# A change to a kernel

A Trainium2 kernel in Tile for eight cores. Each change is traced through the code before it is run; then its result is given, and at the end why.

## The inputs

From the reference program:

~~~python
D_MODEL = 1024
BATCH = 1
SEQ = 512
DEPTH = 1
D_ATTN = 512
HEAD_DIM = 64
N_ATTN_HEADS = D_ATTN // HEAD_DIM
D_CONV = D_MODEL - D_ATTN
N_CONV_GROUPS = D_CONV // 64
CONV_WIDTH = 3
Q_BLOCK = 128
D_IN_PROJ = 3 * D_ATTN + 3 * D_CONV
N_GROUPS = 4
EXPERTS_PER_GROUP = 8
N_EXPERTS = N_GROUPS * EXPERTS_PER_GROUP
TOP_K_IN_GROUP = 2
D_EXPERT = 256
DEEPNORM_ALPHA = (2.0 * DEPTH) ** 0.25
DEEPNORM_BETA = (8.0 * DEPTH) ** -0.25
N_ADA = 6
LN_EPS = 1e-5
kernel_name = "hybrid_stickbreak_shortconv_hmoe_deepnorm_adaln"
_drawn_inputs = setup_float32
def setup_float32(seed: int = 0) -> dict:
    key = jax.random.key(0)
    ks = jax.random.split(key, 20)
    f32 = jnp.float32
    d = D_MODEL
    x = jax.random.normal(ks[0], (BATCH, SEQ, d), f32)
    c = jax.random.normal(ks[1], (BATCH, d), f32)
    w_ada = jax.random.normal(ks[2], (DEPTH, d, N_ADA * d), f32) * (0.1 * d ** -0.5)
    ada_noise = 0.01 * jax.random.normal(ks[3], (DEPTH, N_ADA, d), f32)
    gate_bias = jnp.array([0.0, 0.0, 1.0, 0.0, 0.0, 1.0], f32)[None, :, None]
    b_ada = (ada_noise + gate_bias).reshape(DEPTH, N_ADA * d)
    w_in = jax.random.normal(ks[4], (DEPTH, d, D_IN_PROJ), f32) * d ** -0.5
    conv_w = jax.random.normal(ks[5], (DEPTH, CONV_WIDTH, D_CONV), f32) * CONV_WIDTH ** -0.5
    w_out = jax.random.normal(ks[6], (DEPTH, d, d), f32) * (d ** -0.5 * DEEPNORM_BETA)
    ln1_g = 1.0 + 0.01 * jax.random.normal(ks[7], (DEPTH, d), f32)
    ln1_b = 0.01 * jax.random.normal(ks[8], (DEPTH, d), f32)
    w_router_group = jax.random.normal(ks[9], (DEPTH, d, N_GROUPS), f32) * d ** -0.5
    b_router_group = 0.01 * jax.random.normal(ks[10], (DEPTH, N_GROUPS), f32)
    w_router_expert = jax.random.normal(ks[11], (DEPTH, d, N_EXPERTS), f32) * d ** -0.5
    b_router_expert = 0.01 * jax.random.normal(ks[12], (DEPTH, N_EXPERTS), f32)
    w_gate = jax.random.normal(ks[13], (DEPTH, N_EXPERTS, d, D_EXPERT), f32) * d ** -0.5
    w_up = jax.random.normal(ks[14], (DEPTH, N_EXPERTS, d, D_EXPERT), f32) * d ** -0.5
    w_down = jax.random.normal(ks[15], (DEPTH, N_EXPERTS, D_EXPERT, d), f32) \
        * (D_EXPERT ** -0.5 * DEEPNORM_BETA)
    ln2_g = 1.0 + 0.01 * jax.random.normal(ks[16], (DEPTH, d), f32)
    ln2_b = 0.01 * jax.random.normal(ks[17], (DEPTH, d), f32)
    return {"x": x, "c": c, "w_ada": w_ada, "b_ada": b_ada, "w_in": w_in,
            "conv_w": conv_w, "w_out": w_out, "ln1_g": ln1_g, "ln1_b": ln1_b,
            "w_router_group": w_router_group, "b_router_group": b_router_group,
            "w_router_expert": w_router_expert, "b_router_expert": b_router_expert,
            "w_gate": w_gate, "w_up": w_up, "w_down": w_down,
            "ln2_g": ln2_g, "ln2_b": ln2_b}
def setup_float32(seed=0):
    import zlib
    import numpy as np
    out = dict(_drawn_inputs(seed))
    spreads = {}
    factors = {'ln1_g': 4.21,
     'ln1_b': 4.394,
     'b_router_group': 8.0,
     'b_router_expert': 7.73,
     'ln2_g': 5.714,
     'ln2_b': 5.744}
    for name, (base, spread) in spreads.items():
        noise = np.random.default_rng([zlib.crc32(name.encode()), seed]).standard_normal(out[name].shape)
        drawn = base * np.exp(spread * noise) if base else spread * noise
        out[name] = __import__('jax').numpy.asarray(drawn.astype(out[name].dtype))
    for name, factor in factors.items():
        out[name] = (out[name] * factor).astype(out[name].dtype)
    return out
def setup_inputs():
    return {k: jnp.asarray(v).astype(jnp.bfloat16) for k, v in setup_float32(0).items()}
~~~

## The kernel

This version passes the check below.

~~~python
import concourse.bass as bass
from concourse import mybir
ACT = mybir.ActivationFunctionType
ALU = mybir.AluOpType
AX = mybir.AxisListType
ENG = mybir.EngineType
BF = mybir.dt.bfloat16
F32 = mybir.dt.float32
I32 = mybir.dt.int32
U32 = mybir.dt.uint32
GROUPS = [list(range(8))]
ALPHA = 2.0 ** 0.25
EPS = 1e-5
SCALE = 64 ** -0.5
NEG = -1e30
def input_shard_spec():
    e8 = ("core_a", "core_b", "hbm")
    return {
        "w_ada": (None, e8, None),
        "c": (None, e8),
        "conv_w": (None, None, e8),
        "w_router_group": (None, e8, None),
        "w_router_expert": (None, e8, None),
        "w_gate": (None, e8, None, None),
        "w_up": (None, e8, None, None),
        "w_down": (None, e8, None, None),
    }
def kernel(tc, ins, outs):
    nc = tc.nc
    out = outs[0][0]
    with tc.sbuf_pool(name="sb", bufs=1) as sb, tc.psum_pool(name="ps", bufs=1) as pp:
        with tc.manual_schedule(engines={ENG.PE, ENG.DVE, ENG.Activation, ENG.SP}):
            _body(tc, nc, ins, out, sb, pp)
def _body(tc, nc, ins, out, sb, pp):
    def T(name, shape, dt=F32, tag=None):
        return sb.tile(shape, dt, name=name, tag=tag or name)
    def P(bank, name, shape, dt=F32):
        return pp.tile(shape, dt, name=name, tag="b%d" % bank)
    def coll(dst, sems=1):
        return tc.collective(replica_groups=GROUPS, shared_outs=[dst], sems=sems)
    def send(cc, dst, src, k=0, **kw):
        inc = cc.remote_dma_broadcast_einops(dst, src, remote_sem=cc.sems[k], **kw)
        cc.wait_inc(cc.sems[k], inc, acquire=[dst])
    mm = nc.tensor.matmul
    tr = nc.tensor.transpose
    V, A, G = nc.vector, nc.scalar, nc.gpsimd
    sync_dep = mybir.DependencyInfo(mybir.DependencyClass.Sync, mybir.DependencyReason.DATA)
    chain = []
    def load(dst, src, depth=4):
        d = nc.sync.dma_start(out=dst, in_=src)
        if depth and len(chain) >= depth:
            tc.add_manual_dep(d.ins, chain[-depth].ins.name, sync_dep, reason="load pacing")
        chain.append(d)
        return d
    dum = T("dum", [128, 1])
    G.memset(dum[:], 0.0)
    A.activation(dum[:], dum[:], ACT.Sigmoid)
    ccol = T("ccol", [128, 1], BF)
    nc.sync.dma_start(out=ccol[:], in_=ins["c"].rearrange("o p -> p o"))
    wada1 = T("wada1", [128, 2048], BF)
    nc.sync.dma_start(out=wada1[:], in_=ins["w_ada"][0, :, 0:2048])
    brow = T("brow", [48, 128], BF)
    nc.sync.dma_start(out=brow[:], in_=ins["b_ada"].rearrange("o (n p) -> (o n) p", p=128))
    ap1 = T("ap1", [128, 34])
    ap1b = ap1[:].bitcast(BF)
    nc.sync.dma_start(out=ap1b[:, 32:64], in_=ins["w_router_expert"][0])
    nc.sync.dma_start(out=ap1b[:, 64:68], in_=ins["w_router_group"][0])
    xa = T("xa", [128, 4, 1024], BF)
    xv = ins["x"][0].rearrange("(a p) d -> p a d", p=128)
    for a in range(4):
        nc.scalar.dma_start(out=xa[:, a], in_=xv[:, a])
    pid = nc.sync.partition_id()
    win = T("win", [128, 8, 6, 64], BF)
    winv = ins["w_in"][0].rearrange("(k p) (s c) -> p k s c", p=128, s=6)
    lrow = T("lrow", [32, 128], BF)
    cwt = T("cwt", [128, 3], BF)
    rb = T("rb", [1, 36], BF)
    small = [(lrow[8 * n:8 * n + 8, :], ins[nm].rearrange("o (n p) -> (o n) p", p=128)) for n, nm in enumerate(("ln1_g", "ln1_b", "ln2_g", "ln2_b"))]
    small += [(cwt[64:128, :], ins["conv_w"].rearrange("o k c -> c (o k)")),
              (rb[:, 0:32], ins["b_router_expert"][:, :]), (rb[:, 32:36], ins["b_router_group"][:, :])]
    small = small[4:5] + small[0:4] + small[5:7]
    for s, ws in enumerate((0, 1, 2, 4, 3, 5)):
        nc.sync.dma_start(out=win[:, :, s, :], in_=winv[:, :, ws, bass.ds(pid * 64, 64)])
        if s >= 3:
            nc.sync.dma_start(out=small[s - 3][0], in_=small[s - 3][1])
    wada2 = T("wada2", [128, 4096], BF)
    for n in range(4):
        load(wada2[:, n * 1024:(n + 1) * 1024], ins["w_ada"][0, :, 2048 + n * 1024:2048 + (n + 1) * 1024])
        nc.sync.dma_start(out=small[3 + n][0], in_=small[3 + n][1])
    xo = T("xo", [128, 512], BF)
    for h in range(2):
        load(xo[h * 64:(h + 1) * 64, :], ins["x"][0, bass.ds(pid * 64, 64), h * 512:(h + 1) * 512])
    wout = T("wout", [128, 8, 1024], BF)
    wov = ins["w_out"][0].rearrange("(s k p) n -> s p k n", s=2, p=64)
    for k in range(4):
        for s in range(2):
            load(wout[s * 64:(s + 1) * 64, 2 * k:2 * k + 2], wov[s, :, 2 * k:2 * k + 2])
    wg = T("wg", [128, 4, 8, 256], BF)
    wu = T("wu", [128, 4, 8, 256], BF)
    wd = T("wd", [128, 4, 2, 1024], BF)
    for e in range(4):
        for t, nm in ((wg, "w_gate"), (wu, "w_up")):
            for hh in range(2):
                load(t[:, e, 4 * hh:4 * hh + 4], ins[nm][0, e].rearrange("(k p) f -> p k f", p=128)[:, 4 * hh:4 * hh + 4])
    for hf in range(2):
        for e in range(4):
            load(wd[:, e, :, hf * 512:(hf + 1) * 512], ins["w_down"][0, e].rearrange("(f p) n -> p f n", p=128)[:, :, hf * 512:(hf + 1) * 512])
    idb = T("idb", [128, 128], BF)
    G.memset(idb[:], 1.0)
    G.affine_select(out=idb[:], in_=idb[:], pattern=[[-1, 128]], compare_op=ALU.is_equal, fill=0.0, base=0, channel_multiplier=1)
    negm = T("negm", [128, 128], BF)
    G.memset(negm[:], 0.0)
    G.affine_select(out=negm[:], in_=negm[:], pattern=[[-1, 128]], compare_op=ALU.is_gt, fill=-1e9, base=0, channel_multiplier=1)
    tri = T("tri", [128, 128], BF)
    G.memset(tri[:], 1.0)
    G.affine_select(out=tri[:], in_=tri[:], pattern=[[1, 128]], compare_op=ALU.is_gt, fill=0.0, base=0, channel_multiplier=-1)
    ones = T("ones", [128, 128], BF)
    G.memset(ones[:], 1.0)
    onef = T("onef", [128, 64])
    G.memset(onef[:], 1.0)
    mhalf = T("mhalf", [128, 1])
    G.memset(mhalf[:], -0.5)
    iota32 = T("iota32", [64, 32])
    G.iota(iota32[:], pattern=[[1, 32]], base=0, channel_multiplier=0, allow_small_or_imprecise_dtypes=True)
    iota64 = T("iota64", [128, 64])
    G.iota(iota64[:], pattern=[[1, 64]], base=1, channel_multiplier=0, allow_small_or_imprecise_dtypes=True)
    ip = T("ip", [128, 1], I32)
    G.iota(ip[:], pattern=[[0, 1]], base=0, channel_multiplier=1)
    selv = T("selv", [128, 2, 32])
    G.iota(selv[:], pattern=[[-16, 2], [1, 32]], base=0, channel_multiplier=0, allow_small_or_imprecise_dtypes=True)
    lg = T("lg", [64, 40])
    G.memset(lg[:, 36:40], NEG)
    u = T("u", [128, 514], BF)
    G.memset(u[64:128, 0:2], 0.0)
    pr = []
    for i in range(4):
        L = (i + 1) * 128
        t = T("pr%d" % i, [128, L + 1])
        G.memset(t[:, L:L + 1], 1.0)
        pr.append(t)
    idf2 = T("idf2", [128, 256])
    idf = idf2[:, 0:128]
    V.tensor_copy(idf2[:, 0:128], idb[:])
    V.tensor_copy(idf2[:, 128:256], idb[:])
    ipm = T("ipm", [128, 1], I32)
    V.tensor_scalar(ipm[:], ip[:], 15, None, ALU.bitwise_and)
    sel = T("sel", [128, 2, 32], BF)
    V.tensor_scalar(sel[:], selv[:], ipm[:], None, ALU.is_equal)
    csg = T("csg", [128, 1])
    A.activation(csg[:], ccol[:], ACT.Sigmoid)
    cs = T("cs", [128, 1], BF)
    V.tensor_tensor(out=cs[:], in0=ccol[:], in1=csg[:], op=ALU.mult)
    ag1 = T("ag1", [128, 8, 34])
    with coll(ag1[:]) as cc:
        pa1 = P(7, "pa1", [128, 16])
        for n in range(16):
            mm(pa1[:, n:n + 1], lhsT=wada1[:, n * 128:(n + 1) * 128], rhs=cs[:], start=True, stop=True)
        V.tensor_copy(ap1[:, 0:16], pa1[:])
        pbc = P(6, "pbc", [128, 48], BF)
        tr(pbc[:], brow[:], idb[0:48, 0:48])
        bcol = T("bcol", [128, 48])
        V.tensor_copy(bcol[:], pbc[:])
        send(cc, ag1[:], ap1[:], repeat="R p f -> S p R f")
    xT = [P(q, "xT%d" % q, [128, 2, 512], BF) for q in range(4)]
    for a in range(4):
        for k in range(8):
            tr(xT[k // 2][:, k % 2, a * 128:(a + 1) * 128], xa[:, a, k * 128:(k + 1) * 128], idb[:])
    ad1 = T("ad1", [128, 16])
    V.tensor_reduce(out=ad1[:], in_=ag1[:, :, 0:16].rearrange("p r n -> p n r"), axis=AX.X, op=ALU.add)
    V.tensor_tensor(out=ad1[:], in0=ad1[:], in1=bcol[:, 0:16], op=ALU.add)
    sc1 = T("sc1", [128, 8])
    V.tensor_scalar(sc1[:], ad1[:, 8:16], 1.0, None, ALU.add)
    hT = T("hT", [128, 8, 512], BF)
    for k in range(8):
        src = xT[k // 2][:, k % 2, :]
        if k in (0, 2, 4, 5, 7):
            V.tensor_scalar(hT[:, k], src, sc1[:, k:k + 1], ad1[:, k:k + 1], ALU.mult, ALU.add)
        else:
            A.activation(hT[:, k], src, ACT.Identity, bias=ad1[:, k:k + 1], scale=sc1[:, k:k + 1])
    cat = T("cat", [128, 512], BF)
    catG = T("catG", [128, 8, 64], BF)
    ag2 = T("ag2", [128, 8, 32])
    ap2 = T("ap2", [128, 32])
    pm = [P(4 + m, "pm%d" % m, [128, 512]) for m in range(3)]
    def proj(m, ks):
        for k in ks:
            mm(pm[m][:], lhsT=win[:, k, 2 * m:2 * m + 2, :].rearrange("p s c -> p (s c)"), rhs=hT[:, k], start=(k == 0), stop=(k == 7))
    proj(0, range(8))
    qT = T("qT", [64, 512], BF)
    kT = T("kT", [64, 512], BF)
    A.copy(qT[:], pm[0][0:64, :])
    V.tensor_copy(kT[:], pm[0][64:128, :])
    proj(1, range(4))
    z = {}
    for i in (3, 2, 1, 0):
        L = (i + 1) * 128
        t = P(i, "z%d" % i, [128, L])
        mm(t[:], lhsT=qT[:, i * 128:(i + 1) * 128], rhs=kT[:, 0:L], start=True, stop=False, skip_group_check=True)
        mm(t[:, i * 128:L], lhsT=idb[:], rhs=negm[:], start=False, stop=True, skip_group_check=True)
        z[i] = t
    proj(1, range(4, 8))
    proj(2, range(8))
    st, sg, at = {}, {}, {}
    for i in (3, 2, 1, 0):
        L = (i + 1) * 128
        st[i] = T("st%d" % i, [128, L])
        sg[i] = T("sg%d" % i, [128, L])
        at[i] = T("at%d" % i, [128, L], BF)
        A.activation(st[i][:], z[i][:], ACT.Sigmoid, scale=-SCALE)
    for i in (3, 2, 1, 0):
        A.activation(sg[i][:], z[i][:], ACT.Sigmoid, scale=SCALE)
    vc = T("vc", [128, 512], BF)
    A.copy(vc[:], pm[1][:])
    cb = T("cb", [128, 512])
    A.copy(cb[64:128], pm[2][0:64, :])
    def scan(i):
        L = (i + 1) * 128
        V.tensor_tensor_scan(pr[i][:, 0:L][:, ::-1], st[i][:, ::-1], onef[:, 0:1].to_broadcast([128, L]), 1.0, ALU.mult, ALU.mult)
    def amul(i, e):
        e.tensor_tensor(out=at[i][:], in0=sg[i][:], in1=pr[i][:, 1:(i + 1) * 128 + 1], op=ALU.mult)
    scan(3)
    amul(3, G)
    scan(2)
    amul(2, G)
    scan(1)
    scan(0)
    amul(1, V)
    pv = P(7, "pv", [128, 4, 64], BF)
    for j in range(4):
        tr(pv[:, j], vc[0:64, j * 128:(j + 1) * 128], idb[0:64, 0:64])
    v = T("v", [128, 4, 64], BF)
    amul(0, V)
    V.tensor_copy(v[:], pv[:])
    V.tensor_tensor(out=u[64:128, 2:514], in0=pm[2][64:128, :], in1=vc[64:128, :], op=ALU.mult)
    cwf = T("cwf", [128, 3])
    G.tensor_copy(cwf[64:128], cwt[64:128])
    dg = T("dg", [128, 3, 64], BF)
    for k in range(3):
        G.tensor_scalar(dg[64:128, k], idb[64:128, 64:128], cwf[64:128, k:k + 1], None, ALU.mult)
    po = P(5, "po", [64, 512])
    def attn(i):
        pt = P(i, "pt%d" % i, [128, i + 1, 128], BF)
        for j in range(i + 1):
            tr(pt[:, j], at[i][:, j * 128:(j + 1) * 128], idb[:])
        aT = T("aT%d" % i, [128, i + 1, 128], BF)
        A.copy(aT[:], pt[:])
        return aT
    def av(i, aT):
        for j in range(i + 1):
            mm(po[:, i * 128:(i + 1) * 128], lhsT=v[:, j], rhs=aT[:, j], start=(j == 0), stop=(j == i))
    with coll(ag2[:]) as cc:
        pa2 = P(6, "pa2", [128, 32])
        a3 = attn(3)
        a2 = attn(2)
        a1 = attn(1)
        a0 = attn(0)
        for n in range(32):
            mm(pa2[:, n:n + 1], lhsT=wada2[:, n * 128:(n + 1) * 128], rhs=cs[:], start=True, stop=True)
        V.tensor_copy(ap2[:], pa2[:])
        send(cc, ag2[:], ap2[:], repeat="R p f -> S p R f")
    with coll(catG[:]) as cc:
        av(3, a3)
        av(2, a2)
        pcv = P(4, "pcv", [128, 512])
        for k in range(3):
            mm(pcv[64:128], lhsT=dg[64:128, k], rhs=u[64:128, k:k + 512], start=(k == 0), stop=(k == 2))
        V.tensor_tensor(out=cat[64:128], in0=pcv[64:128], in1=cb[64:128], op=ALU.mult)
        av(1, a1)
        av(0, a0)
        A.copy(cat[0:64], po[:])
        send(cc, catG[:], cat[:], rearrange="R p (S t) -> S p R t")
    plc = P(7, "plc", [128, 32], BF)
    tr(plc[:], lrow[:], idb[0:32, 0:32])
    lcol = T("lcol", [128, 32])
    V.tensor_copy(lcol[:], plc[:])
    ad2 = T("ad2", [128, 32])
    V.tensor_reduce(out=ad2[:], in_=ag2[:].rearrange("p r n -> p n r"), axis=AX.X, op=ALU.add)
    V.tensor_tensor(out=ad2[:], in0=ad2[:], in1=bcol[:, 16:48], op=ALU.add)
    cols = T("cols", [128, 4, 8])
    V.tensor_copy(cols[:, 0], ad2[:, 0:8])
    V.tensor_copy(cols[:, 1], ad2[:, 24:32])
    V.tensor_scalar(cols[:, 2:4].rearrange("p a b -> p (a b)"), lcol[:, 0:16], ALPHA, None, ALU.mult)
    chi = T("chi", [128, 6, 8], BF)
    V.tensor_copy(chi[:, 0:4], cols[:])
    V.tensor_copy(chi[:, 4:6].rearrange("p a b -> p (a b)"), lcol[:, 16:32])
    clo = T("clo", [128, 4, 8], BF)
    V.tensor_tensor(out=clo[:], in0=cols[:], in1=chi[:, 0:4], op=ALU.subtract)
    def row(w, bank, eng, np_=2):
        m, nb_ = 128 // np_, 8 // np_
        r = P(bank, "prow%d" % w, [128, nb_ * 128])
        for j in range(nb_):
            for h in range(np_):
                o = r[h * m:(h + 1) * m, j * 128:(j + 1) * 128]
                n = h * nb_ + j
                tp = (0, h * m)
                mm(o, lhsT=chi[:, w, n:n + 1].to_broadcast([128, m]), rhs=idb[:], start=True, stop=(w >= 4), tile_position=tp)
                if w < 4:
                    mm(o, lhsT=clo[:, w, n:n + 1].to_broadcast([128, m]), rhs=idb[:], start=False, stop=True, tile_position=tp)
        t = T("row%d" % w, [128, nb_ * 128])
        (A.copy if eng is A else V.tensor_copy)(t[:], r[:])
        return t
    gate1r = row(0, 0, A)
    gb = T("gb", [128, 2, 8])
    V.scalar_tensor_tensor(gb[:, 0], ad2[:, 16:24], 1.0, lcol[:, 0:8], ALU.add, ALU.mult)
    V.scalar_tensor_tensor(gb[:, 1], ad2[:, 16:24], 1.0, lcol[:, 8:16], ALU.add, ALU.mult)
    V.tensor_tensor(out=gb[:, 1], in0=gb[:, 1], in1=ad2[:, 8:16], op=ALU.add)
    ng2 = T("ng2", [128, 8])
    V.tensor_scalar(ng2[:], gb[:, 0], -1.0, None, ALU.mult)
    wrf = T("wrf", [128, 8, 36])
    V.tensor_copy(wrf[:], ag1[:].bitcast(BF)[:, :, 32:68])
    wrg = T("wrg", [128, 8, 36])
    V.tensor_tensor(out=wrg[:], in0=wrf[:], in1=ng2[:].unsqueeze(2).to_broadcast([128, 8, 36]), op=ALU.mult)
    rbf = T("rbf", [1, 36])
    V.tensor_copy(rbf[:], rb[:])
    def rstd(mv, nm):
        rs = T("rs" + nm, [128, 1])
        ve = T("ve" + nm, [128, 1])
        V.tensor_scalar(ve[:], mv[:, 1:2], EPS, None, ALU.add)
        G.tensor_tensor(out=rs[:], in0=ve[:], in1=mhalf[:], op=ALU.pow)
        return rs
    H = T("H", [128, 8, 512], BF)
    nb = T("nb", [128, 512], BF)
    with coll(H[:]) as cc:
        pmx = [P(4 + c, "pmx%d" % c, [128, 256]) for c in range(2)]
        for k in range(8):
            for c in range(2):
                for h in range(2):
                    mm(pmx[c][h * 64:(h + 1) * 64], lhsT=catG[:, k], rhs=wout[:, k, h * 512 + c * 256:h * 512 + (c + 1) * 256], start=(k == 0), stop=(k == 7))
        pbi = P(1, "pbi", [64, 36])
        mm(pbi[:], lhsT=onef[0:1, 0:64], rhs=rbf[:], start=True, stop=False)
        for n in range(8):
            mm(pbi[:], lhsT=gb[:, 1, n:n + 1].to_broadcast([128, 64]), rhs=wrf[:, n], start=False, stop=(n == 7))
        pcw = P(2, "pcw", [64, 36])
        for n in range(8):
            mm(pcw[:], lhsT=onef[:], rhs=wrg[:, n], start=(n == 0), stop=(n == 7))
        bib = T("bib", [64, 36])
        A.copy(bib[:], pbi[:])
        cwb = T("cwb", [64, 36])
        A.copy(cwb[:], pcw[:])
        y1 = T("y1", [128, 512])
        st61 = T("st61", [128, 2, 6])
        pnT = P(6, "pnT", [128, 4, 128])
        for c in range(2):
            cs_ = slice(c * 256, (c + 1) * 256)
            V.tensor_tensor(out=y1[:, cs_], in0=pmx[c][:], in1=gate1r[:, cs_], op=ALU.mult)
            V.scalar_tensor_tensor(y1[:, cs_], xo[:, cs_], ALPHA, y1[:, cs_], ALU.mult, ALU.add)
            V.bn_stats(st61[:, c], y1[:, cs_])
        for j in range(2):
            tr(pnT[:, j], y1[:, j * 128:(j + 1) * 128], idf)
        pst = P(3, "pst1", [128, 24])
        sf = st61[:].rearrange("p c s -> p (c s)")
        mm(pst[:, 0:12], lhsT=idf, rhs=sf, start=True, stop=True)
        mm(pst[:, 12:24], lhsT=idf2[:, 64:192], rhs=sf, start=True, stop=True)
        for j in range(2, 4):
            tr(pnT[:, j], y1[:, j * 128:(j + 1) * 128], idf)
        nT = T("nT", [128, 4, 128])
        A.copy(nT[:], pnT[:])
        mv1 = T("mv1", [128, 2])
        V.bn_aggr(mv1[:], pst[:])
        rs1 = rstd(mv1, "1")
        V.tensor_scalar(nb[:], y1[:], mv1[:, 0:1], rs1[:], ALU.subtract, ALU.mult)
        send(cc, H[:], nb[:], repeat="R (q p) f -> S (R p) q f", sizes={"p": 16})
    cw = T("cw", [128, 4, 4])
    comb = T("comb", [64, 32])
    with coll(cw[:]) as cc:
        plg = P(7, "plg", [64, 36])
        for h in range(2):
            for j in range(4):
                mm(plg[:], lhsT=nT[:, j, h * 64:(h + 1) * 64], rhs=wrg[:, h * 4 + j], start=(h == 0 and j == 0), stop=(h == 1 and j == 3))
        t1 = T("t1", [64, 36])
        V.scalar_tensor_tensor(t1[:], cwb[:], mv1[0:64, 0:1], plg[:], ALU.mult, ALU.subtract)
        V.scalar_tensor_tensor(lg[:, 0:36], t1[:], rs1[0:64], bib[:], ALU.mult, ALU.add)
        gm = T("gm", [64, 8])
        V.max(gm[:], lg[:, 32:40])
        gi = T("gi", [64, 8], U32)
        V.max_index(gi[:], gm[:], lg[:, 32:40])
        sn = T("sn", [64, 4])
        A.activation(sn[:], lg[:, 32:36], ACT.Sigmoid, bias=gm[:, 0:1], scale=-1.0)
        pen = T("pen", [64, 4])
        V.tensor_scalar(pen[:], iota32[:, 0:4], gi[:, 0:1], NEG, ALU.not_equal, ALU.mult)
        elm = T("elm", [64, 4, 8])
        V.tensor_tensor(out=elm[:], in0=lg[:, 0:32].rearrange("p (g e) -> p g e", g=4), in1=pen[:].unsqueeze(2).to_broadcast([64, 4, 8]), op=ALU.add)
        elf = elm[:].rearrange("p g e -> p (g e)")
        tm = T("tm", [64, 8])
        V.max(tm[:], elf)
        dd = T("dd", [64, 2])
        V.tensor_tensor(out=dd[:], in0=tm[:, 0:2], in1=tm[:, 0:2][:, ::-1], op=ALU.subtract)
        sp = T("sp", [64, 2])
        A.activation(sp[:], dd[:], ACT.Sigmoid)
        V.reciprocal(sn[:], sn[:])
        ti = T("ti", [64, 8], U32)
        V.max_index(ti[:], tm[:], elf)
        gs = T("gs", [64, 1])
        V.tensor_reduce(out=gs[:], in_=sn[:], axis=AX.X, op=ALU.add)
        V.tensor_scalar(gs[:], gs[:], -4.0, None, ALU.add)
        V.reciprocal(gs[:], gs[:])
        w2 = T("w2", [64, 2])
        V.tensor_scalar(w2[:], sp[:], gs[:], None, ALU.mult)
        c0 = T("c0", [64, 32])
        V.scalar_tensor_tensor(c0[:], iota32[:], ti[:, 0:1], w2[:, 0:1].to_broadcast([64, 32]), ALU.is_equal, ALU.mult)
        c1 = T("c1", [64, 32])
        V.scalar_tensor_tensor(c1[:], iota32[:], ti[:, 1:2], w2[:, 1:2].to_broadcast([64, 32]), ALU.is_equal, ALU.mult)
        V.tensor_tensor(out=comb[:], in0=c0[:], in1=c1[:], op=ALU.add)
        send(cc, cw[:], comb[:], rearrange="R (a p) (S e) -> S (R p) a e", sizes={"p": 16, "e": 4})
    g1r = row(2, 3, A)
    b1r = row(3, 5, A)
    g2r = row(4, 0, A, np_=4)
    b2r = row(5, 3, A, np_=4)
    gate2r = T("gate2r", [128, 2, 512])
    for h in range(2):
        r = P(1 + h, "prg%d" % h, [128, 512])
        for j in range(4):
            o = r[:, j * 128:(j + 1) * 128]
            n = h * 4 + j
            mm(o, lhsT=chi[:, 1, n:n + 1].to_broadcast([128, 128]), rhs=idb[:], start=True, stop=False)
            mm(o, lhsT=clo[:, 1, n:n + 1].to_broadcast([128, 128]), rhs=idb[:], start=False, stop=True)
        A.copy(gate2r[:, h], r[:])
    nbias = T("nbias", [128, 1])
    V.scalar_tensor_tensor(nbias[:], mv1[:, 0:1], -1.0, rs1[:], ALU.mult, ALU.mult)
    n1 = T("n1", [128, 512])
    A.activation(n1[:], y1[:], ACT.Identity, bias=nbias[:], scale=rs1[:])
    yr = T("yr", [128, 2, 4, 512], BF)
    yp = T("yp", [128, 2, 4, 512], BF, tag="hT")
    with tc.collective(replica_groups=GROUPS, shared_outs=[yr[:]], sems=3) as cc:
        mk = T("mk", [128, 4, 4], BF)
        V.tensor_scalar(mk[:].rearrange("p a e -> p (a e)"), cw[:].rearrange("p a e -> p (a e)"), 0.0, None, ALU.not_equal)
        ppos = P(7, "ppos", [128, 4, 4])
        mm(ppos[:], lhsT=tri[:], rhs=mk[:], start=True, stop=False, skip_group_check=True)
        for a in range(3):
            for b in range(a + 1, 4):
                mm(ppos[:, b], lhsT=ones[:], rhs=mk[:, a], start=False, stop=(a == 2), skip_group_check=True)
        posm = T("posm", [128, 4, 4])
        V.scalar_tensor_tensor(posm[:], ppos[:], 1.0, mk[:], ALU.add, ALU.mult)
        oh = T("oh", [128, 4, 4, 64], BF)
        ow = T("ow", [128, 4, 4, 64], BF)
        for a in range(4):
            V.tensor_tensor(out=oh[:, a], in0=iota64[:].unsqueeze(1).to_broadcast([128, 4, 64]), in1=posm[:, a].unsqueeze(2).to_broadcast([128, 4, 64]), op=ALU.is_equal)
        hg = T("hg", [128, 8, 256], BF, tag="wada1")
        pow_ = None
        for q in range(4):
            pg = P(q, "pg%d" % q, [128, 2, 256])
            for kk in range(2):
                d = q * 2 + kk
                h, j = d // 4, d % 4
                for a in range(4):
                    mm(pg[:, kk], lhsT=H[:, h * 4 + a, j * 128:(j + 1) * 128], rhs=oh[:, a].rearrange("p e s -> p (e s)"), start=(a == 0), stop=(a == 3))
            d = q * 2
            A.activation(hg[:, d], pg[:, 0], ACT.Identity, bias=gb[:, 1, d:d + 1], scale=gb[:, 0, d:d + 1])
            d += 1
            V.tensor_scalar(hg[:, d], pg[:, 1], gb[:, 0, d:d + 1], gb[:, 1, d:d + 1], ALU.mult, ALU.add)
        for a in range(4):
            V.tensor_tensor(out=ow[:, a], in0=oh[:, a], in1=cw[:, a].unsqueeze(2).to_broadcast([128, 4, 64]), op=ALU.mult)
        ys = T("ys", [128, 2, 1024], BF)
        hid = []
        for pr_ in range(2):
            pgu = P(5 + pr_, "pgu%d" % pr_, [128, 2, 2, 2, 64])
            for ee in range(2):
                e = pr_ * 2 + ee
                for gu, w in ((0, wg), (1, wu)):
                    for f in range(2):
                        for k in range(8):
                            mm(pgu[:, gu, ee, f], lhsT=w[:, e, k, f * 128:(f + 1) * 128], rhs=hg[:, k, e * 64:(e + 1) * 64], start=(k == 0), stop=(k == 7))
            sgt = T("sgt%d" % pr_, [128, 256])
            gv = pgu[:, 0].rearrange("p e f s -> p (e f s)")
            uv = pgu[:, 1].rearrange("p e f s -> p (e f s)")
            A.activation(sgt[:], gv, ACT.Sigmoid)
            V.tensor_tensor(out=sgt[:], in0=gv, in1=sgt[:], op=ALU.mult)
            hd = T("hid%d" % pr_, [128, 2, 2, 64], BF)
            V.tensor_tensor(out=hd[:].rearrange("p e f s -> p (e f s)"), in0=uv, in1=sgt[:], op=ALU.mult)
            hid.append(hd)
            if pr_ == 0:
                pow_ = P(4, "pow", [128, 4, 2, 128], BF)
                for a in range(4):
                    for q in range(2):
                        tr(pow_[:, a, q], ow[:, a, 2 * q:2 * q + 2].rearrange("p e s -> p (e s)"), idb[:])
                owT = T("owT", [128, 4, 2, 128], BF)
                A.copy(owT[:], pow_[:])
                x1 = T("x1", [128, 512])
                V.tensor_tensor(out=x1[:], in0=n1[:], in1=g1r[:], op=ALU.mult)
                V.tensor_tensor(out=x1[:], in0=x1[:], in1=b1r[:], op=ALU.add)
        pz = [P(6 + t, "pz%d" % t, [128, 256]) for t in range(2)]
        for t in range(2):
            for q in range(4):
                h = q // 2
                mm(pz[t][q * 32:(q + 1) * 32], lhsT=idf2[h * 64:(h + 1) * 64, h * 64 + t * 32:h * 64 + t * 32 + 32],
                   rhs=x1[h * 64:(h + 1) * 64, (q % 2) * 256:(q % 2 + 1) * 256], start=True, stop=False, tile_position=(h * 64, q * 32), skip_group_check=True)
        def add(t, hf):
            for a in range(2):
                for q in (2 * hf, 2 * hf + 1):
                    mm(pz[t][q * 32:(q + 1) * 32], lhsT=sel[:, a], rhs=yr[:, hf, 2 * t + a, (q % 2) * 256:(q % 2 + 1) * 256],
                       start=False, stop=(a == 1), tile_position=(0, q * 32), skip_group_check=True)
        for hf in range(2):
            for pr_ in range(2):
                pd = P(4 + pr_, "pd%d%d" % (pr_, hf), [128, 512])
                for f in range(2):
                    for ee in range(2):
                        mm(pd[ee * 64:(ee + 1) * 64], lhsT=hid[pr_][:, ee, f], rhs=wd[:, pr_ * 2 + ee, f, hf * 512:(hf + 1) * 512], start=(f == 0), stop=(f == 1))
                V.tensor_tensor(out=ys[:, pr_, hf * 512:(hf + 1) * 512], in0=pd[:], in1=gate2r[:, hf], op=ALU.mult)
            for a in range(4):
                py = P(a, "py%d%d" % (hf, a), [128, 512])
                for pr_ in range(2):
                    mm(py[:], lhsT=owT[:, a, pr_], rhs=ys[:, pr_, hf * 512:(hf + 1) * 512], start=(pr_ == 0), stop=(pr_ == 1))
                (V.tensor_copy if a % 2 else A.copy)(yp[:, hf, a], py[:])
                if hf == 1 and a % 2:
                    send(cc, yr[:, 1, a - 1:a + 1], yp[:, 1, a - 1:a + 1], k=1 + a // 2, rearrange="R (S p) a f -> S (R p) a f", sizes={"p": 16})
            if hf == 0:
                send(cc, yr[:, 0], yp[:, 0], k=0, rearrange="R (S p) a f -> S (R p) a f", sizes={"p": 16})
        add(0, 0)
        add(1, 0)
        add(0, 1)
        add(1, 1)
    def ln2(t):
        st6 = T("st62%d" % t, [128, 6])
        V.bn_stats(st6[:], pz[t][:])
        pst = P(2 + t, "pst2%d" % t, [128, 24])
        for k in range(4):
            mm(pst[:, 6 * k:6 * k + 6], lhsT=idf2[:, 32 * k:32 * k + 128], rhs=st6[:], start=True, stop=True)
        mv = T("mv2%d" % t, [128, 2])
        V.bn_aggr(mv[:], pst[:])
        rs = rstd(mv, "2%d" % t)
        y2 = T("y2%d" % t, [128, 256])
        V.scalar_tensor_tensor(y2[:], pz[t][:], mv[:, 0:1], g2r[:], ALU.subtract, ALU.mult)
        o2 = T("o2%d" % t, [128, 256], BF)
        V.scalar_tensor_tensor(o2[:], y2[:], rs[:], b2r[:], ALU.mult, ALU.add)
        return o2
    O = T("O", [128, 2, 8, 256], BF, tag="xa")
    with tc.collective(replica_groups=GROUPS, shared_outs=[O[:]], sems=2) as cc:
        for t in range(2):
            o2 = ln2(t)
            send(cc, O[:, t], o2[:], k=t, repeat="R p f -> S p R f")
    ov = out.rearrange("(r t i) (q f) -> t q i r f", r=8, t=2, q=4)
    for t in range(2):
        for q in range(4):
            (nc.scalar if q % 2 else nc.sync).dma_start(out=ov[t, q], in_=O[q * 32:(q + 1) * 32, t])
~~~

## The check

Each version is built for the chip and then run in the instruction-level simulator with its race detector on. The run must end, and the outputs must be finite and agree with the reference within bounds. A version can fail by a data race, a semaphore race, a deadlock, NaN or inf, wrong values, a read of memory that it has not written, or a refusal by the build. The simulator fills memory that was never written with NaN and refuses most reads of bytes that still belong to an earlier tile. Tile gives a tile its slot at its first write; tiles of one tag take their slots in the order in which the code first writes them, while other ready work may be reordered; a deadlock over slots is found when the kernel is built.

## Change 1, to the kernel above

~~~diff
--- before.py
+++ after.py
@@ -57,14 +57,14 @@
     A.activation(dum[:], dum[:], ACT.Sigmoid)
     ccol = T("ccol", [128, 1], BF)
     nc.sync.dma_start(out=ccol[:], in_=ins["c"].rearrange("o p -> p o"))
+    ap1 = T("ap1", [128, 34])
+    ap1b = ap1[:].bitcast(BF)
+    nc.sync.dma_start(out=ap1b[:, 32:64], in_=ins["w_router_expert"][0])
+    nc.sync.dma_start(out=ap1b[:, 64:68], in_=ins["w_router_group"][0])
     wada1 = T("wada1", [128, 2048], BF)
     nc.sync.dma_start(out=wada1[:], in_=ins["w_ada"][0, :, 0:2048])
     brow = T("brow", [48, 128], BF)
     nc.sync.dma_start(out=brow[:], in_=ins["b_ada"].rearrange("o (n p) -> (o n) p", p=128))
-    ap1 = T("ap1", [128, 34])
-    ap1b = ap1[:].bitcast(BF)
-    nc.sync.dma_start(out=ap1b[:, 32:64], in_=ins["w_router_expert"][0])
-    nc.sync.dma_start(out=ap1b[:, 64:68], in_=ins["w_router_group"][0])
     xa = T("xa", [128, 4, 1024], BF)
     xv = ins["x"][0].rearrange("(a p) d -> p a d", p=128)
     for a in range(4):
@@ -90,21 +90,34 @@
     xo = T("xo", [128, 512], BF)
     for h in range(2):
         load(xo[h * 64:(h + 1) * 64, :], ins["x"][0, bass.ds(pid * 64, 64), h * 512:(h + 1) * 512])
-    wout = T("wout", [128, 8, 1024], BF)
-    wov = ins["w_out"][0].rearrange("(s k p) n -> s p k n", s=2, p=64)
-    for k in range(4):
-        for s in range(2):
-            load(wout[s * 64:(s + 1) * 64, 2 * k:2 * k + 2], wov[s, :, 2 * k:2 * k + 2])
+    wo = T("wo", [128, 1024], BF)
+    for s in range(2):
+        load(wo[s * 64:(s + 1) * 64, :], ins["w_out"][0, bass.ds(pid * 64 + s * 512, 64), :])
     wg = T("wg", [128, 4, 8, 256], BF)
     wu = T("wu", [128, 4, 8, 256], BF)
     wd = T("wd", [128, 4, 2, 1024], BF)
+    rest = []
     for e in range(4):
         for t, nm in ((wg, "w_gate"), (wu, "w_up")):
             for hh in range(2):
-                load(t[:, e, 4 * hh:4 * hh + 4], ins[nm][0, e].rearrange("(k p) f -> p k f", p=128)[:, 4 * hh:4 * hh + 4])
-    for hf in range(2):
-        for e in range(4):
-            load(wd[:, e, :, hf * 512:(hf + 1) * 512], ins["w_down"][0, e].rearrange("(f p) n -> p f n", p=128)[:, :, hf * 512:(hf + 1) * 512])
+                rest.append((t[:, e, 4 * hh:4 * hh + 4], ins[nm][0, e].rearrange("(k p) f -> p k f", p=128)[:, 4 * hh:4 * hh + 4]))
+    for e in range(4):
+        for f in range(2):
+            rest.append((wd[:, e, f], ins["w_down"][0, e, f * 128:(f + 1) * 128, :]))
+    def ld(n, gate=None):
+        for _ in range(n):
+            d = load(*rest.pop(0))
+            if gate is not None:
+                tc.add_manual_dep(d.ins, gate.ins.name, sync_dep, reason="load pacing")
+    ld(6)
+    zz = T("zz", [128, 512], BF)
+    V.memset(zz[:], 0.0)
+    nw = [0]
+    def warm(n, bank):
+        nw[0] += 1
+        pw = P(bank, "pw%d" % nw[0], [128, 512])
+        for _ in range(n):
+            mm(pw[:], lhsT=zz[:, 0:128], rhs=zz[:], start=True, stop=True)
     idb = T("idb", [128, 128], BF)
     G.memset(idb[:], 1.0)
     G.affine_select(out=idb[:], in_=idb[:], pattern=[[-1, 128]], compare_op=ALU.is_equal, fill=0.0, base=0, channel_multiplier=1)
@@ -126,8 +139,8 @@
     G.iota(iota64[:], pattern=[[1, 64]], base=1, channel_multiplier=0, allow_small_or_imprecise_dtypes=True)
     ip = T("ip", [128, 1], I32)
     G.iota(ip[:], pattern=[[0, 1]], base=0, channel_multiplier=1)
-    selv = T("selv", [128, 2, 32])
-    G.iota(selv[:], pattern=[[-16, 2], [1, 32]], base=0, channel_multiplier=0, allow_small_or_imprecise_dtypes=True)
+    selv = T("selv", [128, 4, 64])
+    G.iota(selv[:], pattern=[[-16, 4], [1, 64]], base=0, channel_multiplier=0, allow_small_or_imprecise_dtypes=True)
     lg = T("lg", [64, 40])
     G.memset(lg[:, 36:40], NEG)
     u = T("u", [128, 514], BF)
@@ -144,7 +157,7 @@
     V.tensor_copy(idf2[:, 128:256], idb[:])
     ipm = T("ipm", [128, 1], I32)
     V.tensor_scalar(ipm[:], ip[:], 15, None, ALU.bitwise_and)
-    sel = T("sel", [128, 2, 32], BF)
+    sel = T("sel", [128, 4, 64], BF)
     V.tensor_scalar(sel[:], selv[:], ipm[:], None, ALU.is_equal)
     csg = T("csg", [128, 1])
     A.activation(csg[:], ccol[:], ACT.Sigmoid)
@@ -152,6 +165,7 @@
     V.tensor_tensor(out=cs[:], in0=ccol[:], in1=csg[:], op=ALU.mult)
     ag1 = T("ag1", [128, 8, 34])
     with coll(ag1[:]) as cc:
+        warm(8, 5)
         pa1 = P(7, "pa1", [128, 16])
         for n in range(16):
             mm(pa1[:, n:n + 1], lhsT=wada1[:, n * 128:(n + 1) * 128], rhs=cs[:], start=True, stop=True)
@@ -163,6 +177,7 @@
         send(cc, ag1[:], ap1[:], repeat="R p f -> S p R f")
     xT = [P(q, "xT%d" % q, [128, 2, 512], BF) for q in range(4)]
     for a in range(4):
+        warm(1, 5)
         for k in range(8):
             tr(xT[k // 2][:, k % 2, a * 128:(a + 1) * 128], xa[:, a, k * 128:(k + 1) * 128], idb[:])
     ad1 = T("ad1", [128, 16])
@@ -177,15 +192,16 @@
             V.tensor_scalar(hT[:, k], src, sc1[:, k:k + 1], ad1[:, k:k + 1], ALU.mult, ALU.add)
         else:
             A.activation(hT[:, k], src, ACT.Identity, bias=ad1[:, k:k + 1], scale=sc1[:, k:k + 1])
-    cat = T("cat", [128, 512], BF)
-    catG = T("catG", [128, 8, 64], BF)
+    catp = T("catp", [128, 4, 8, 16], BF)
     ag2 = T("ag2", [128, 8, 32])
     ap2 = T("ap2", [128, 32])
     pm = [P(4 + m, "pm%d" % m, [128, 512]) for m in range(3)]
     def proj(m, ks):
         for k in ks:
             mm(pm[m][:], lhsT=win[:, k, 2 * m:2 * m + 2, :].rearrange("p s c -> p (s c)"), rhs=hT[:, k], start=(k == 0), stop=(k == 7))
-    proj(0, range(8))
+    warm(4, 5)
+    for k in range(8):
+        proj(0, [k])
     qT = T("qT", [64, 512], BF)
     kT = T("kT", [64, 512], BF)
     A.copy(qT[:], pm[0][0:64, :])
@@ -225,13 +241,6 @@
     scan(1)
     scan(0)
     amul(1, V)
-    pv = P(7, "pv", [128, 4, 64], BF)
-    for j in range(4):
-        tr(pv[:, j], vc[0:64, j * 128:(j + 1) * 128], idb[0:64, 0:64])
-    v = T("v", [128, 4, 64], BF)
-    amul(0, V)
-    V.tensor_copy(v[:], pv[:])
-    V.tensor_tensor(out=u[64:128, 2:514], in0=pm[2][64:128, :], in1=vc[64:128, :], op=ALU.mult)
     cwf = T("cwf", [128, 3])
     G.tensor_copy(cwf[64:128], cwt[64:128])
     dg = T("dg", [128, 3, 64], BF)
@@ -250,41 +259,60 @@
             mm(po[:, i * 128:(i + 1) * 128], lhsT=v[:, j], rhs=aT[:, j], start=(j == 0), stop=(j == i))
     with coll(ag2[:]) as cc:
         pa2 = P(6, "pa2", [128, 32])
-        a3 = attn(3)
-        a2 = attn(2)
-        a1 = attn(1)
-        a0 = attn(0)
         for n in range(32):
             mm(pa2[:, n:n + 1], lhsT=wada2[:, n * 128:(n + 1) * 128], rhs=cs[:], start=True, stop=True)
-        V.tensor_copy(ap2[:], pa2[:])
+        A.copy(ap2[:], pa2[:])
         send(cc, ag2[:], ap2[:], repeat="R p f -> S p R f")
-    with coll(catG[:]) as cc:
-        av(3, a3)
-        av(2, a2)
-        pcv = P(4, "pcv", [128, 512])
-        for k in range(3):
-            mm(pcv[64:128], lhsT=dg[64:128, k], rhs=u[64:128, k:k + 512], start=(k == 0), stop=(k == 2))
-        V.tensor_tensor(out=cat[64:128], in0=pcv[64:128], in1=cb[64:128], op=ALU.mult)
-        av(1, a1)
-        av(0, a0)
-        A.copy(cat[0:64], po[:])
-        send(cc, catG[:], cat[:], rearrange="R p (S t) -> S p R t")
-    plc = P(7, "plc", [128, 32], BF)
+    pv = P(7, "pv", [128, 4, 64], BF)
+    for j in range(4):
+        tr(pv[:, j], vc[0:64, j * 128:(j + 1) * 128], idb[0:64, 0:64])
+    v = T("v", [128, 4, 64], BF)
+    amul(0, V)
+    V.tensor_copy(v[:], pv[:])
+    V.tensor_tensor(out=u[64:128, 2:514], in0=pm[2][64:128, :], in1=vc[64:128, :], op=ALU.mult)
+    a3 = attn(3)
+    a2 = attn(2)
+    av(3, a3)
+    pcv = P(4, "pcv", [128, 512])
+    for k in range(3):
+        mm(pcv[64:128], lhsT=dg[64:128, k], rhs=u[64:128, k:k + 512], start=(k == 0), stop=(k == 2))
+    a1 = attn(1)
+    a0 = attn(0)
+    av(2, a2)
+    av(1, a1)
+    av(0, a0)
+    nat = "c (S a p) -> c S a p"
+    V.tensor_tensor(out=catp[64:128].rearrange("c a S p -> c S a p"), in0=pcv[64:128].rearrange(nat, S=8, a=4),
+                    in1=cb[64:128].rearrange(nat, S=8, a=4), op=ALU.mult)
+    cat_done = A.copy(catp[0:64].rearrange("c a S p -> c S a p"), po[:].rearrange(nat, S=8, a=4))
+    ld(2, cat_done)
+    ymp = T("ymp", [128, 4, 1024], BF)
+    ymr = T("ymr", [128, 4, 1024], BF)
+    pmx = [P(6 + c, "pmx%d" % c, [128, 256]) for c in range(2)]
+    with tc.collective(replica_groups=GROUPS, shared_outs=[ymr[:]], sems=4) as cc:
+        for a in range(4):
+            for h in range(2):
+                py = P(2 * (a % 2) + h, "pmp%d%d" % (a, h), [128, 512])
+                mm(py[:], lhsT=catp[:, a].rearrange("c S p -> c (S p)"), rhs=wo[:, h * 512:(h + 1) * 512], start=True, stop=True)
+                (V.tensor_copy if h else A.copy)(ymp[:, a, h * 512:(h + 1) * 512], py[:])
+            send(cc, ymr[:, a], ymp[:, a], k=a, rearrange="R (S p) f -> S (R p) f", sizes={"p": 16})
+    ad2 = T("ad2", [128, 32])
+    V.tensor_reduce(out=ad2[:], in_=ag2[:].rearrange("p r n -> p n r"), axis=AX.X, op=ALU.add)
+    V.tensor_tensor(out=ad2[:], in0=ad2[:], in1=bcol[:, 16:48], op=ALU.add)
+    chi = T("chi", [128, 6, 8], BF)
+    clo = T("clo", [128, 4, 8], BF)
+    V.tensor_copy(chi[:, 0], ad2[:, 0:8])
+    V.tensor_tensor(out=clo[:, 0], in0=ad2[:, 0:8], in1=chi[:, 0], op=ALU.subtract)
+    plc = P(4, "plc", [128, 32], BF)
     tr(plc[:], lrow[:], idb[0:32, 0:32])
     lcol = T("lcol", [128, 32])
     V.tensor_copy(lcol[:], plc[:])
-    ad2 = T("ad2", [128, 32])
-    V.tensor_reduce(out=ad2[:], in_=ag2[:].rearrange("p r n -> p n r"), axis=AX.X, op=ALU.add)
-    V.tensor_tensor(out=ad2[:], in0=ad2[:], in1=bcol[:, 16:48], op=ALU.add)
     cols = T("cols", [128, 4, 8])
-    V.tensor_copy(cols[:, 0], ad2[:, 0:8])
     V.tensor_copy(cols[:, 1], ad2[:, 24:32])
     V.tensor_scalar(cols[:, 2:4].rearrange("p a b -> p (a b)"), lcol[:, 0:16], ALPHA, None, ALU.mult)
-    chi = T("chi", [128, 6, 8], BF)
-    V.tensor_copy(chi[:, 0:4], cols[:])
+    V.tensor_copy(chi[:, 1:4], cols[:, 1:4])
     V.tensor_copy(chi[:, 4:6].rearrange("p a b -> p (a b)"), lcol[:, 16:32])
-    clo = T("clo", [128, 4, 8], BF)
-    V.tensor_tensor(out=clo[:], in0=cols[:], in1=chi[:, 0:4], op=ALU.subtract)
+    V.tensor_tensor(out=clo[:, 1:4], in0=cols[:, 1:4], in1=chi[:, 1:4], op=ALU.subtract)
     def row(w, bank, eng, np_=2):
         m, nb_ = 128 // np_, 8 // np_
         r = P(bank, "prow%d" % w, [128, nb_ * 128])
@@ -299,7 +327,7 @@
         t = T("row%d" % w, [128, nb_ * 128])
         (A.copy if eng is A else V.tensor_copy)(t[:], r[:])
         return t
-    gate1r = row(0, 0, A)
+    gate1r = row(0, 5, A)
     gb = T("gb", [128, 2, 8])
     V.scalar_tensor_tensor(gb[:, 0], ad2[:, 16:24], 1.0, lcol[:, 0:8], ALU.add, ALU.mult)
     V.scalar_tensor_tensor(gb[:, 1], ad2[:, 16:24], 1.0, lcol[:, 8:16], ALU.add, ALU.mult)
@@ -321,11 +349,10 @@
     H = T("H", [128, 8, 512], BF)
     nb = T("nb", [128, 512], BF)
     with coll(H[:]) as cc:
-        pmx = [P(4 + c, "pmx%d" % c, [128, 256]) for c in range(2)]
-        for k in range(8):
+        for a in range(4):
             for c in range(2):
                 for h in range(2):
-                    mm(pmx[c][h * 64:(h + 1) * 64], lhsT=catG[:, k], rhs=wout[:, k, h * 512 + c * 256:h * 512 + (c + 1) * 256], start=(k == 0), stop=(k == 7))
+                    mm(pmx[c][h * 64:(h + 1) * 64], lhsT=sel[:, a], rhs=ymr[:, a, h * 512 + c * 256:h * 512 + (c + 1) * 256], start=(a == 0), stop=(a == 3))
         pbi = P(1, "pbi", [64, 36])
         mm(pbi[:], lhsT=onef[0:1, 0:64], rhs=rbf[:], start=True, stop=False)
         for n in range(8):
@@ -339,12 +366,13 @@
         A.copy(cwb[:], pcw[:])
         y1 = T("y1", [128, 512])
         st61 = T("st61", [128, 2, 6])
-        pnT = P(6, "pnT", [128, 4, 128])
+        pnT = P(0, "pnT", [128, 4, 128])
         for c in range(2):
             cs_ = slice(c * 256, (c + 1) * 256)
-            V.tensor_tensor(out=y1[:, cs_], in0=pmx[c][:], in1=gate1r[:, cs_], op=ALU.mult)
+            y1_ = V.tensor_tensor(out=y1[:, cs_], in0=pmx[c][:], in1=gate1r[:, cs_], op=ALU.mult)
             V.scalar_tensor_tensor(y1[:, cs_], xo[:, cs_], ALPHA, y1[:, cs_], ALU.mult, ALU.add)
             V.bn_stats(st61[:, c], y1[:, cs_])
+        ld(5, y1_)
         for j in range(2):
             tr(pnT[:, j], y1[:, j * 128:(j + 1) * 128], idf)
         pst = P(3, "pst1", [128, 24])
@@ -369,7 +397,8 @@
                 mm(plg[:], lhsT=nT[:, j, h * 64:(h + 1) * 64], rhs=wrg[:, h * 4 + j], start=(h == 0 and j == 0), stop=(h == 1 and j == 3))
         t1 = T("t1", [64, 36])
         V.scalar_tensor_tensor(t1[:], cwb[:], mv1[0:64, 0:1], plg[:], ALU.mult, ALU.subtract)
-        V.scalar_tensor_tensor(lg[:, 0:36], t1[:], rs1[0:64], bib[:], ALU.mult, ALU.add)
+        lg_ = V.scalar_tensor_tensor(lg[:, 0:36], t1[:], rs1[0:64], bib[:], ALU.mult, ALU.add)
+        ld(2, lg_)
         gm = T("gm", [64, 8])
         V.max(gm[:], lg[:, 32:40])
         gi = T("gi", [64, 8], U32)
@@ -419,11 +448,16 @@
     V.scalar_tensor_tensor(nbias[:], mv1[:, 0:1], -1.0, rs1[:], ALU.mult, ALU.mult)
     n1 = T("n1", [128, 512])
     A.activation(n1[:], y1[:], ACT.Identity, bias=nbias[:], scale=rs1[:])
-    yr = T("yr", [128, 2, 4, 512], BF)
-    yp = T("yp", [128, 2, 4, 512], BF, tag="hT")
-    with tc.collective(replica_groups=GROUPS, shared_outs=[yr[:]], sems=3) as cc:
+    x1 = T("x1", [128, 512])
+    V.tensor_tensor(out=x1[:], in0=n1[:], in1=g1r[:], op=ALU.mult)
+    V.tensor_tensor(out=x1[:], in0=x1[:], in1=b1r[:], op=ALU.add)
+    warm(8, 6)
+    yr = T("yr", [128, 4, 2, 512], BF)
+    yp = T("yp", [128, 4, 2, 512], BF, tag="hT")
+    with tc.collective(replica_groups=GROUPS, shared_outs=[yr[:]], sems=4) as cc:
         mk = T("mk", [128, 4, 4], BF)
-        V.tensor_scalar(mk[:].rearrange("p a e -> p (a e)"), cw[:].rearrange("p a e -> p (a e)"), 0.0, None, ALU.not_equal)
+        mk_ = V.tensor_scalar(mk[:].rearrange("p a e -> p (a e)"), cw[:].rearrange("p a e -> p (a e)"), 0.0, None, ALU.not_equal)
+        ld(len(rest), mk_)
         ppos = P(7, "ppos", [128, 4, 4])
         mm(ppos[:], lhsT=tri[:], rhs=mk[:], start=True, stop=False, skip_group_check=True)
         for a in range(3):
@@ -451,10 +485,19 @@
         for a in range(4):
             V.tensor_tensor(out=ow[:, a], in0=oh[:, a], in1=cw[:, a].unsqueeze(2).to_broadcast([128, 4, 64]), op=ALU.mult)
         ys = T("ys", [128, 2, 1024], BF)
+        def down(pr_, hf):
+            pd = P(2 * pr_ + hf, "pd%d%d" % (pr_, hf), [128, 512])
+            for f in range(2):
+                for ee in range(2):
+                    mm(pd[ee * 64:(ee + 1) * 64], lhsT=hid[pr_][:, ee, f], rhs=wd[:, pr_ * 2 + ee, f, hf * 512:(hf + 1) * 512], start=(f == 0), stop=(f == 1))
+            V.tensor_tensor(out=ys[:, pr_, hf * 512:(hf + 1) * 512], in0=pd[:], in1=gate2r[:, hf], op=ALU.mult)
         hid = []
         for pr_ in range(2):
             pgu = P(5 + pr_, "pgu%d" % pr_, [128, 2, 2, 2, 64])
             for ee in range(2):
+                if pr_ and ee:
+                    for hf in range(2):
+                        down(0, hf)
                 e = pr_ * 2 + ee
                 for gu, w in ((0, wg), (1, wu)):
                     for f in range(2):
@@ -475,10 +518,7 @@
                         tr(pow_[:, a, q], ow[:, a, 2 * q:2 * q + 2].rearrange("p e s -> p (e s)"), idb[:])
                 owT = T("owT", [128, 4, 2, 128], BF)
                 A.copy(owT[:], pow_[:])
-                x1 = T("x1", [128, 512])
-                V.tensor_tensor(out=x1[:], in0=n1[:], in1=g1r[:], op=ALU.mult)
-                V.tensor_tensor(out=x1[:], in0=x1[:], in1=b1r[:], op=ALU.add)
-        pz = [P(6 + t, "pz%d" % t, [128, 256]) for t in range(2)]
+        pz = [P((7, 5)[t], "pz%d" % t, [128, 256]) for t in range(2)]
         for t in range(2):
             for q in range(4):
                 h = q // 2
@@ -487,28 +527,23 @@
         def add(t, hf):
             for a in range(2):
                 for q in (2 * hf, 2 * hf + 1):
-                    mm(pz[t][q * 32:(q + 1) * 32], lhsT=sel[:, a], rhs=yr[:, hf, 2 * t + a, (q % 2) * 256:(q % 2 + 1) * 256],
+                    mm(pz[t][q * 32:(q + 1) * 32], lhsT=sel[:, a, 0:32], rhs=yr[:, 2 * t + a, hf, (q % 2) * 256:(q % 2 + 1) * 256],
                        start=False, stop=(a == 1), tile_position=(0, q * 32), skip_group_check=True)
-        for hf in range(2):
-            for pr_ in range(2):
-                pd = P(4 + pr_, "pd%d%d" % (pr_, hf), [128, 512])
-                for f in range(2):
-                    for ee in range(2):
-                        mm(pd[ee * 64:(ee + 1) * 64], lhsT=hid[pr_][:, ee, f], rhs=wd[:, pr_ * 2 + ee, f, hf * 512:(hf + 1) * 512], start=(f == 0), stop=(f == 1))
-                V.tensor_tensor(out=ys[:, pr_, hf * 512:(hf + 1) * 512], in0=pd[:], in1=gate2r[:, hf], op=ALU.mult)
-            for a in range(4):
-                py = P(a, "py%d%d" % (hf, a), [128, 512])
-                for pr_ in range(2):
-                    mm(py[:], lhsT=owT[:, a, pr_], rhs=ys[:, pr_, hf * 512:(hf + 1) * 512], start=(pr_ == 0), stop=(pr_ == 1))
-                (V.tensor_copy if a % 2 else A.copy)(yp[:, hf, a], py[:])
-                if hf == 1 and a % 2:
-                    send(cc, yr[:, 1, a - 1:a + 1], yp[:, 1, a - 1:a + 1], k=1 + a // 2, rearrange="R (S p) a f -> S (R p) a f", sizes={"p": 16})
-            if hf == 0:
-                send(cc, yr[:, 0], yp[:, 0], k=0, rearrange="R (S p) a f -> S (R p) a f", sizes={"p": 16})
-        add(0, 0)
-        add(1, 0)
-        add(0, 1)
-        add(1, 1)
+        down(1, 0)
+        down(1, 1)
+        n = 0
+        for t in range(2):
+            for hf in range(2):
+                for a in (2 * t, 2 * t + 1):
+                    py = P((4, 6, 0, 1, 2, 3)[n % 6], "py%d" % n, [128, 512])
+                    for pr_ in range(2):
+                        mm(py[:], lhsT=owT[:, a, pr_], rhs=ys[:, pr_, hf * 512:(hf + 1) * 512], start=(pr_ == 0), stop=(pr_ == 1))
+                    (V.tensor_copy if n in (2, 5, 7) else A.copy)(yp[:, a, hf], py[:])
+                    n += 1
+                send(cc, yr[:, 2 * t:2 * t + 2, hf], yp[:, 2 * t:2 * t + 2, hf], k=2 * t + hf, rearrange="R (S p) a f -> S (R p) a f", sizes={"p": 16})
+        for t in range(2):
+            for hf in range(2):
+                add(t, hf)
     def ln2(t):
         st6 = T("st62%d" % t, [128, 6])
         V.bn_stats(st6[:], pz[t][:])
~~~

### Trace

1. The hunks, in order.
 - The `ap1` loads move ahead of `wada1`.
 - `wout` (8 x 1024 bf16) becomes `wo` (1024). The expert loads go into the list `rest`, issued by `ld`, some with a gate. `zz` and `warm` are new.
 - `selv` and `sel` grow to [128, 4, 64].
 - `warm` calls: `warm(8, 5)`, four `warm(1, 5)`, `warm(4, 5)`. `cat`/`catG` become `catp`.
 - The block `pv`, `v`, `amul(0, V)`, `u` is taken out after `amul(1, V)`.
 - In the `ag2` collective the `attn` calls go and `ap2` is copied by ScalarE. The `catG` collective is replaced by the moved `pv`/`v`/`u` block, attention, `catp`, and a collective on `ymr` with four semaphores. `pmx` moves to banks 6 and 7, `plc` to bank 4.
 - `gate1r` goes to bank 5, the mix sum uses `sel` and `ymr`, `pnT` goes to bank 0, gated `ld(5)` and `ld(2)` appear.
 - `x1` moves up, `warm(8, 6)` is added, `yr` becomes [128, 4, 2, 512] with four semaphores, `ld(len(rest), mk_)` is added.
 - `down` puts `pd` in banks 0 to 3, `pz` goes to banks 7 and 5, and `py` takes six banks in turn.

2. Loads. `rest` holds 4*2*2 = 16 gate/up entries and 8 down entries, 24 in all. Issued: 6, then 2, 5, 2, and `len(rest)` = 9. That empties the list. The first 8 cover experts 0 and 1 of `wg` and `wu`, the next 7 reach most of expert 3, and the last 9 hold its final `w_up` half and all of `wd`. All are written before the `pgu` and `pd` reads in code order. Each gate (`cat_done`, `y1_`, `lg_`, `mk_`) is produced from work that needs none of the loads behind it. The gates themselves form no cycle.

3. `wo` rows: s = 0 reads w_out rows `pid*64`, s = 1 reads `pid*64 + 512`. Partitions 0-63 of `catp` hold this core's attention head and 64-127 its conv group, so the rows match.

4. Token mapping. `nat` splits a token as S*64 + a*16 + p. `catp[:, a]` gives output partition S*16+p, sent to core S, landing at partition R*16+p of `ymr[:, a]`. `sel[:, a]` is 1 where column - 16a equals partition & 15. Column 16a+p therefore sums p over all R. With a = 0..3 the 64 columns are covered once. For a = 3, columns 48 to 63 match. The final sum uses `sel[:, a, 0:32]` with a in 0, 1, which is the former table. Values close.

5. Space. Per partition, out go 16384 (`wout`), 1024 (`cat`), 1024 (`catG`); in come 2048, 8192, 8192, 1024 (`catp`), 1024 (`zz`), 768 and 384. The net is +3200 B. The largest tiles and the rest add to roughly 170 KiB against about 208 KiB usable, so the growth does not bring the sum near the limit.

6. Bank 5 early. `pw1` to `pw6` go there, while `pm[1]` is made before `warm(4, 5)` runs. Does the earlier `tile()` call matter? A slot is given at first write, and `pm[1]` is first written in `proj(1, range(4))`, after `pw6`. Nobody reads `pw`, so its release needs only TensorE's own writes. Then `po` in bank 5 needs `A.copy(vc[:], pm[1][:])`, which is earlier. Closed. `zz` is filled by `V.memset` before the first `warm`.

7. Bank 6 in the middle. `pm = [P(4 + m, ...) for m in range(3)]` puts `pm[2]` in bank 6. `pa2 = P(6, "pa2", [128, 32])` uses the same tag with one slot. Who reads `pm[2]`, and when? `A.copy(cb[64:128], pm[2][0:64, :])` is before `scan`. The second reader is `V.tensor_tensor(out=u[64:128, 2:514], in0=pm[2][64:128, :], ...)`. Before the change it stood ahead of the `ag2` collective. Now it stands after it. Does `pa2` merely wait a little longer, or can it never start?

8. Engine by engine, since PE, DVE, Activation and SP are under `tc.manual_schedule` and keep the written order:
 - TensorE: 32 matmuls into `pa2`, then `tr(pv[:, j], ...)` for j = 0..3, then `attn(3)`.
 - VectorE: `scan(3)`, `scan(2)`, `scan(1)`, `scan(0)`, `amul(1, V)`, `amul(0, V)`, `V.tensor_copy(v[:], pv[:])`, then the `u` product.
 - The first `pa2` matmul (n = 0) needs the slot of tag b6, held by `pm[2]` until the `u` product has read it.
 - The `u` product stands behind `V.tensor_copy(v[:], pv[:])` on VectorE, a strict FIFO as the Trainium skill on PSUM says of its queue.
 - That copy needs the four `pv` transposes.
 - The transposes stand behind the `pa2` matmuls on TensorE, and the Trainium skill on TensorE states that only LDWEIGHTS is pulled ahead; the matmuls, transposes included, stay in program order.
 So the chain is `pa2` -> `u` -> copy of `v` -> `pv` -> `pa2`, a closed cycle.

9. Is there a way out? A second slot would break it, but `pp` has `bufs=1` and tag b6 is one bank. Disjoint columns do not help, since the tile is a full [128, 512] fp32 bank. GpSimd is free of the manual order, but no link of the chain runs on it. Even without the `pv` link, the last reader of `pm[2]` is written after the first write of the next tile of its tag. The cycle does not depend on timing or data.

10. Remaining banks, briefly. `pv` in 7 follows `pa1`, long read. `pcv` in 4 follows `pm[0]`, read by `qT` and `kT`. The `pmp` tiles in 0-3 follow `pt0`-`pt3`, each copied by ScalarE in `attn`. `pmx` in 6 and 7 would follow `pa2` and `pv`, both read earlier. `plc` in 4 follows `pcv`; `prow0` in 5 follows `po`; `pnT` in 0 follows `pmp20`. `warm(8, 6)` follows the reads of `pmx0`.

11. The tail. `down(0, hf)` is called at pr_ = 1, ee = 1, when `hid[0]` is in the list. Its banks 0 and 1 held `pg0` and `pg1`, read into `hg`. `pz` in 7 and 5 follows `ppos` and `pgu0`, both read. `py` n = 0..7 takes banks 4, 6, 0, 1, 2, 3, 4, 6; each was read by its copy before reuse. Semaphore k = 2t+hf gives 0..3, one per send, matching `sems=4`. `pst2` in banks 2 and 3 follows `py4` and `py5`, already copied. Nothing closes wrongly there.

12. Weighing. The value mapping, loads, space and late bank reuse hold. The bank 6 cycle of step 8 is met on every schedule and comes before any output, since slots are resolved when the kernel is built. The forecast is a deadlock between the `pa2` matmuls and the `u` product over the single slot of tag b6, found at the build.

Verdict before the run: it deadlocks (chance of passing: 4 in 100).

### Result

The version deadlocked.

~~~text
concourse.bass_interp.DeadlockException: Deadlock detected!
Tile pa2_394 (needed by I-395, InstMatmult from kernel.py::263) is waiting for a slot of tag 'b6' of pool 'ps' (bufs=1); all of that tag's slots are held by pm2_308.
If the tiles on a line above must be live at the same time, raise bufs= for their tag or give some of them another tag.
Core 0, ins I-396, InstMatmult from kernel.py::263 deadlocked waiting for instruction I-395, InstMatmult from kernel.py::263 to start in instruction I-396
Core 0, ins I-397, InstMatmult from kernel.py::263 deadlocked waiting for instruction I-396, InstMatmult from kernel.py::263 to start in instruction I-397
Core 0, ins I-399, InstMatmult from kernel.py::263 deadlocked waiting for instruction I-397, InstMatmult from kernels/tile_own_8
~~~

## Trying a fix

Step 8 found it: the message's pa2_394, needed by I-395, waits for tag 'b6', held by pm2_308 until the `u` product, which stands behind `pv`. A repair can free `pa2` from that slot; bank 7 keeps the new order, since `pa1` there is already read.

~~~diff
--- before.py
+++ after.py
@@ -259,5 +259,5 @@
             mm(po[:, i * 128:(i + 1) * 128], lhsT=v[:, j], rhs=aT[:, j], start=(j == 0), stop=(j == i))
     with coll(ag2[:]) as cc:
-        pa2 = P(6, "pa2", [128, 32])
+        pa2 = P(7, "pa2", [128, 32])
         for n in range(32):
             mm(pa2[:, n:n + 1], lhsT=wada2[:, n * 128:(n + 1) * 128], rhs=cs[:], start=True, stop=True)
~~~

Bank 7 now holds `pa1`, `pa2`, `pv`, `pmx1`, `plg`, `ppos` and `pz0` in turn. `pa1` is copied into `ap1` early, and the ScalarE copy into `ap2` needs nothing from `pv`, so no cycle remains. In bank 6 `pmx0` follows `pm2` after the `u` product. No space is added. The remaining risk is a hidden second fault, or the router choosing differently because the mix partials are now rounded to bf16 in `ymp`. Chance of passing: 85 in 100.

The patched version passed the check.

The pass confirms that with `pa2` in bank 7 no slot wait closes, and the values stayed within the check's bounds; the patched version was not run on a chip. The patch cures the fault for the check. It keeps the change whole, but the `pv` transposes now wait for the ScalarE copy into `ap2`. Putting the `pv`, `v` and `u` block back ahead of the `ag2` collective is another place to mend, at the cost of that part of the change; it was not run.

## Why change 1 failed

What decides the case is Tile's rule that a slot is freed only after the last access to the tile in it, together with the written order that `manual_schedule` keeps on TensorE and VectorE. The first kernel also had `pa2` in bank 6, but there the `pv` transposes and the `u` product were written before those matmuls, so the slot was free without any work queued behind `pa2`.

On a chip. The build stops while the instructions are being ordered, so no program exists and nothing reaches a chip.

The trace in hindsight. The forecast before the first run was right, and step 8 decided it. The try's forecast held too: no second fault showed, and the bf16 rounding in `ymp` did not break the check.

Step 5 is false in "roughly 170 KiB": adding the printed tiles gives about 195 KiB, still below 208 KiB; its net of +3200 B recounts correctly. Step 9's remark "Even without the `pv` link" names only a code order, which by itself shows no cycle, since VectorE could then free `pm[2]`; not run.

The patched version settles, for the simulator, the doubts on load gates, token mapping, space and later bank reuse in steps 2 to 6, 10 and 11.

To carry over. When a block that holds the last read of a single-slot PSUM tile is moved below another tile's first write in the same bank, follow the engine orders from that read back. If, in the written order that `manual_schedule` keeps, the read waits on work queued behind the new tile's write, the build deadlocks.
